# A change to a kernel

A Trainium2 kernel in raw Bass. Each change is traced through the code before it is run; then its result is given, and at the end why.

## The inputs

From the reference program:

~~~python
D_MODEL = 1024
BATCH = 1
SEQ = 1024
DEPTH = 1
CTX_LEN = 256
GRID_W = 64
GLA_HEADS = 4
GLA_DK = 128
GLA_DV = 256
GLA_KW = GLA_HEADS * GLA_DK
GLA_VW = GLA_HEADS * GLA_DV
GATE_RANK = 16
GATE_NORM = 16.0
CHUNK = 64
ROPE_BASE = 10000.0
POOL_WINDOWS = (2, 4, 8, 16)
POOL_GROUPS = 4
POOL_W = D_MODEL
POOL_GW = POOL_W // POOL_GROUPS
EPS = 1e-6
IN_SPLITS = (GLA_KW, GLA_KW, GLA_VW, GLA_VW, GATE_RANK, GATE_RANK, POOL_W, POOL_W, D_MODEL, D_MODEL)
D_IN = 2 * GLA_KW + 2 * GLA_VW + 2 * GATE_RANK + 2 * POOL_W + 2 * D_MODEL
HEAD_DIM = 64
N_HEADS = D_MODEL // HEAD_DIM
N_FOX_HEADS = N_HEADS // 2
N_SB_HEADS = N_HEADS - N_FOX_HEADS
FOX_WIDTH = N_FOX_HEADS * HEAD_DIM
SB_WIDTH = N_SB_HEADS * HEAD_DIM
MIX_WIDTH = FOX_WIDTH + SB_WIDTH
IN_COLS = 3 * FOX_WIDTH + N_FOX_HEADS + 3 * SB_WIDTH
D_FF = ((8 * D_MODEL // 3 + 127) // 128) * 128
CONV_WIDTH = 3
BLOCK_Q = 128
_drawn_inputs = setup_inputs
def setup_inputs(seed=0):
    out = dict(first_inputs(seed))
    for name, value in second_inputs(seed + 1).items():
        if name != "x":
            out[name + "_2"] = value
    return out
def setup_inputs(seed=0):
    import zlib
    import numpy as np
    out = dict(_drawn_inputs(seed))
    spreads = {}
    factors = {'b_mod': 3.776, 'conv_b_2': 5.013}
    for name, (base, spread) in spreads.items():
        noise = np.random.default_rng([zlib.crc32(name.encode()), seed]).standard_normal(out[name].shape)
        drawn = base * np.exp(spread * noise) if base else spread * noise
        out[name] = __import__('jax').numpy.asarray(drawn.astype(out[name].dtype))
    for name, factor in factors.items():
        out[name] = (out[name] * factor).astype(out[name].dtype)
    return out
~~~

## The kernel

This version passes the check below. Parts that the changes do not touch are left out, as marked.

~~~python
import numpy as np
import concourse.bass as bass
from concourse import mybir
F32 = mybir.dt.float32
F32R = mybir.dt.float32r
BF16 = mybir.dt.bfloat16
U8 = mybir.dt.uint8
U16 = mybir.dt.uint16
ALU = mybir.AluOpType
ACT = mybir.ActivationFunctionType
AX = mybir.AxisListType
P = 128
D = 1024
KT = D // P
T = 1024
TT = T // P
TC = 256
NB = 512
EPS = 1e-6
HEADS, DK, DV = 4, 128, 256
# ... lines 21 to 24 left out
POOL_WINDOWS = (2, 4, 8, 16)
LEVELS = (64, 32, 16, 8, 4, 2, 1)
# ... lines 27 to 37 left out
DFF = 2816
FT = DFF // P
R0 = dict(c=0, cc=8, ng=16, bm=24, bgf=48, bgb=52, gg=56, ps=58, ag=66, fg=74, sg=78, fn=82, fin=90, f1=98)
# ... lines 41 to 64 left out
J_ATT = J_FL + 1
# ... lines 66 to 68 left out
FFN_GROUPS = ((0, 8), (8, 8), (16, 6))
class Steps:
# ... lines 71 to 76 left out
    def mark(self, engine, name, ins, turn=None):
        ins.then_inc(self.sems[engine], 1)
        self.n[engine] += 1
        key = (engine, name) if turn is None else (engine, name, turn)
        assert key not in self.at, key
        self.at[key] = (self.n[engine], self.loop.get(engine))
        return ins
    def value(self, engine, name, turn=None):
# ... lines 85 to 88 left out
        if (engine, name) not in table:
# ... lines 90 to 94 left out
        before, per = self.known.get(loop, (0, 1))
        return before + (n - before) + turn * per
    def wait(self, eng, engine, name, turn=None):
        if type(turn) is int and turn < 0:
            return
        eng.wait_ge(self.sems[engine], self.value(engine, name, turn))
    def wait_last(self, eng, engine, names, turn=None):
        self.wait(eng, engine, max(names, key=lambda name: self.value(engine, name, 0)), turn)
    def settle(self, engine, eng):
        eng.sem_inc(self.settled[engine], 1)
        self.n[engine, "settled"] += 1
    def enter(self, engine, name):
        self.loop[engine] = ("loop", engine, name)
        self.before = self.n[engine]
        self.before_settled = self.n[engine, "settled"]
    def leave(self, engine, turns):
        per = self.n[engine] - self.before
        self.at[self.loop[engine]] = (self.before, per)
        self.n[engine] += (turns - 1) * per
        self.n[engine, "settled"] += (turns - 1) * (self.n[engine, "settled"] - self.before_settled)
        self.loop[engine] = None
def program(nc, a, out, known):
    base = (nc.sbuf_base + 511) // 512 * 512
    KB = 1024
    END = 229344 - base
    def sb(name, off, shape, dt=F32):
        return nc.alloc_sbuf_tensor_at(name, shape, dt, offset=base + off)[tuple(slice(None) for _ in shape)]
    H = [sb("H_hi", 0, [P, KT, T], F32R), sb("H_lo", 32 * KB, [P, KT, T], F32R)]
    w_raw = sb("w_raw", 64 * KB, [P, 2, KT, P])
    w_hi = sb("w_hi", 72 * KB, [P, 2, KT, P], F32R)
    w_lo = sb("w_lo", 80 * KB, [P, 2, KT, P], F32R)
    w_third = [sb("w_third_hi", 64 * KB, [P, KT, P], F32R), sb("w_third_lo", 68 * KB, [P, KT, P], F32R)]
    C0 = 88 * KB
    par = sb("par", C0, [P, R0_ROWS + R1_ROWS + R2_ROWS])
    ident = sb("ident", C0 + 1152, [P, P])
    ones = sb("ones", C0 + 1664, [P, P])
# ... lines 131 to 136 left out
    epsc = sb("epsc", C0 + 4128, [P, 1])
    gains = sb("gains", C0 + 4160, [P, KT])
    W0 = C0 + 4608
    def col(name, i=0):
        return par[:, R0[name] + i:R0[name] + i + 1]
    def conv_col(which, i):
        o = R0_ROWS + which * (2 * FT) + i
        return par[:, bass.ds(o, 1)]
    G = [nc.alloc_psum_tensor(f"G{s}", [P, 2 * NB], F32)[:, :] for s in range(2)]
    S2 = nc.alloc_psum_tensor("S2", [P, 2 * NB], F32)[:, :]
    U2 = nc.alloc_psum_tensor("U2", [P, 2 * NB], F32)[:, :]
    U = [U2[:, 0:NB], U2[:, NB:2 * NB]]
# ... lines 149 to 154 left out
    sem = nc.alloc_semaphore
    w_landed = [sem("w_landed0"), sem("w_landed1")]
    w_hi_made, w_ready, gemm_done = sem("w_hi_made"), sem("w_ready"), sem("gemm_done")
    S = Steps(known)
    S.start(nc, ("pe", "act", "dve", "pool"))
    engines = {"pe": nc.tensor, "act": nc.scalar, "dve": nc.vector, "pool": nc.gpsimd}
    def passes(slot, mov, tiles, dst, n_cols=T, late=None):
        return products((w_hi[:, slot], w_lo[:, slot]), mov, tiles, dst, n_cols, late)
    def products(weights, mov, tiles, dst, n_cols, late=None):
        (whi, wlo), (hi, lo) = weights, mov
        halves = [(n, min(NB, n_cols - n * NB)) for n in range((n_cols + NB - 1) // NB)]
# ... lines 166 to 174 left out
    def gemm(j, slot, mov, freed=None, n_cols=T, kt=KT, pair=None, late=None):
        pe = nc.tensor
        pe.wait_ge(w_ready, j + 1)
        if freed:
            S.wait(pe, *freed)
        passes(slot, mov, range(kt), G[slot] if pair is None else pair, n_cols, late).then_inc(gemm_done, 1)
    def load_w(j, slot, src, kt=KT, first=False):
# ... lines 182 to 184 left out
    def split_hi(eng, j, slot, landed, kt=KT, first=False):
# ... lines 186 to 192 left out
    def split_lo(j, slot, kt=KT):
# ... lines 194 to 196 left out
    def split(j, slot, landed, kt=KT):
# ... lines 198 to 201 left out
    def settle(eng, turn=None):
        S.settle({nc.scalar: "act", nc.vector: "dve"}[eng], eng)
# ... lines 204 to 237 left out
    rstd = take("x_rstd", [P, TT])
# ... lines 239 to 274 left out
    SLOTS = len(pre_w)
    ALL_PRE = PRE_JOBS + [("lr", 0)]
# ... lines 277 to 288 left out
    def pre_load(j):
        src, kt = pre_src(*ALL_PRE[j])
# ... lines 291 to 294 left out
    def pre_hi(eng, j):
        kt = pre_src(*ALL_PRE[j])[1]
        hi, raw = pre_w[j % SLOTS][0][:, 0:kt, :], pre_raw[j % SLOTS][:, 0:kt, :]
# ... lines 298 to 302 left out
    def pre_lo(j):
        kt = pre_src(*ALL_PRE[j])[1]
        (hi, lo), raw = (t[:, 0:kt, :] for t in pre_w[j % SLOTS]), pre_raw[j % SLOTS][:, 0:kt, :]
# ... lines 306 to 311 left out
    def pre_gemm(j):
# ... lines 313 to 318 left out
        mov = hc if kind == "ctx" else d_mov if kind == "p" else H
# ... lines 320 to 330 left out
    with nc.Block() as block:
# ... lines 332 to 487 left out
        def _(act):
# ... lines 489 to 491 left out
            def square(k):
# ... lines 493 to 620 left out
        def _(v):
            def do(name, ins):
                S.mark("dve", name, ins)
                S.wait(v, "dve", name)
            def modulation(q):
                S.wait(v, "pe", ("modulation turned", q))
                ms = slice(4 * q, 4 * q + 4)
                bias = par[:, R0["bm"] + 4 * q:R0["bm"] + 4 * q + 4]
# ... lines 629 to 709 left out
            def states(d):
                if d == 0:
                    S.wait(v, "act", "ctx totals")
                for h in range(HEADS):
                    S.wait(v, "pe", ("ctx updates", d, h))
                    far, near = (0, 1) if d == 0 else (1, 0)
# ... lines 716 to 720 left out
            def pool_windows(t):
                g, m, half = t // 2, t % 2, POOL_WINDOWS[t // 2] // 2
# ... lines 723 to 783 left out
        PAIRS = len(LEVELS) + 2
# ... lines 785 to 794 left out
        def row(d, k):
# ... lines 796 to 835 left out
        def _(pe):
# ... lines 837 to 845 left out
            def job(h, i):
                freed = {0: ("act", "gate evac 2", h - 1), 1: ("act", "gate evac 3", h - 1) if h else ("act", "lr"), 2: ("act", "raw k", h),
# ... lines 848 to 1224 left out
        A = [take("A_hi", [P, KT, T], F32R), take("A_lo", [P, KT, T], F32R)]
        X2 = take("x2", [P, KT, T])
        gs, bs = take("tiles_in", [P, 2, T]), take("tiles_made", [P, 2, T])
        a_landed, x2_stored = sem("a_landed"), sem("x2_stored")
        gs_landed = [sem("gs_landed0"), sem("gs_landed1")]
        def tile2(t, k):
            return t[:, bass.ds(k, 1), :].rearrange("p k t -> p (k t)")
        BRANCHES = (("brb", J_BRB, a["w_branch_b"], H), ("bra", J_BRA, a["w_branch_a"], A), ("out", J_OUT, a["w_out"], H))
        def load_pair(j0, w, i, kt=KT):
            for m in range(2):
                load_w(j0 + 2 * i + m, (j0 + m) % 2, slab(w, 2 * i + m), kt)
        def loads_of_8(j0, w, kt=KT, first=0):
            with nc.sync.Fori(first, KT // 2) as i:
                load_pair(j0, w, i, kt)
        def split_pair(j0, i, kt=KT):
            for m in range(2):
                split(j0 + 2 * i + m, (j0 + m) % 2, i + ((j0 + m) // 2 + 1), kt)
        def splits_of(j0, pairs=KT // 2, kt=KT, first=0):
            with nc.gpsimd.Fori(first, pairs) as i:
                split_pair(j0, i, kt)
        def low_parts(j0, first, pairs, kt=KT):
            with nc.gpsimd.Fori(first, pairs) as i:
                for m in range(2):
                    split_lo(j0 + 2 * i + m, (j0 + m) % 2, kt)
        def products_of_8(name, j0, mov, kt=KT, late=None, freed=None):
            for m in range(2):
                gemm(j0 + m, (j0 + m) % 2, mov, freed[m] if freed else None, kt=kt, late=late)
            S.enter("pe", name)
            with nc.tensor.Fori(1, KT // 2) as i:
                for m in range(2):
                    gemm(j0 + 2 * i + m, (j0 + m) % 2, mov, ("dve", f"{name} job {m}", i - 1), kt=kt)
            S.leave("pe", KT // 2)
# ... lines 1257 to 1297 left out
        def _(sp):
            load_pair(J_BRB, a["w_branch_b"], 0)
            sp.wait_ge(gemm_done, J_BRB)
            for k in range(KT):
                sp.dma_start(H[1][:, k, :].bitcast(F32), b_d[k]).then_inc(b_landed[k], 16)
# ... lines 1303 to 1323 left out
        def _(act):
            S.enter("act", "brb")
            with act.Fori(0, KT // 2) as i:
                for m in range(2):
                    k = 2 * i + m
                    S.wait(act, "dve", f"brb job {m}", i - 1)
                    act.dma_start(gs[:, m, :], row(sgb_d, k)).then_inc(gs_landed[m], 16)
                    act.dma_start(tile2(A[1], k).bitcast(F32), row(a_d, k)).then_inc(a_landed, 16)
# ... lines 1332 to 1337 left out
            with act.Fori(0, KT // 2) as i:
                for m in range(2):
                    S.wait(act, "dve", f"mix {m}", i - 1)
                    act.dma_start(gs[:, m, :], row(sga_d, 2 * i + m)).then_inc(gs_landed[m], 16)
# ... lines 1342 to 1346 left out
            for k in range(KT):
                S.wait(act, "dve", "out job", k - 2)
                act.dma_start(gs[:, k % 2, :], a["xT"][k]).then_inc(gs_landed[k % 2], 16)
                S.wait(act, "dve", "out job", k)
                act.dma_start(x2_d[k], X2[:, k, :]).then_inc(x2_stored, 16)
# ... lines 1352 to 1355 left out
        def _(v):
            def do(name, ins):
                S.mark("dve", name, ins)
                return name
# ... lines 1360 to 1362 left out
            with v.Fori(0, KT // 2) as i:
                for m in range(2):
                    k = 2 * i + m
                    S.wait(v, "act", f"a hi {m}", i)
                    do(f"a lo {m}", v.tensor_tensor(tile2(A[1], k), tile2(A[1], k).bitcast(F32), tile2(A[0], k).bitcast(F32), ALU.subtract))
                    v.wait_ge(gemm_done, J_BRB + k + 1)
# ... lines 1369 to 1373 left out
            with v.Fori(0, KT // 2) as i:
                for m in range(2):
                    k = 2 * i + m
                    v.wait_ge(gemm_done, J_BRA + k + 1)
# ... lines 1378 to 1382 left out
                    S.wait(v, "act", f"mix hi {m}", i)
# ... lines 1384 to 1387 left out
            for k in range(KT):
                v.wait_ge(gemm_done, J_OUT + k + 1)
                v.wait_ge(gs_landed[k % 2], 16 * (k // 2) + 16 * (KT + 1))
                S.mark("dve", "out job", v.scalar_tensor_tensor(X2[:, k, :], G[(J_OUT + k) % 2], mod[:, 16 + k, 0:1], gs[:, k % 2, :], ALU.mult, ALU.add), k)
                end = k == KT - 1
                S.wait(v, "act", "out square", k)
                S.mark("dve", "out sum", v.tensor_tensor(bs[:, 0, :] if end else S2, S2, bs[:, 0, :], ALU.add), k)
                S.wait(v, "act", "out scaled square", k)
                S.mark("dve", "out scaled sum", v.tensor_tensor(bs[:, 1, :] if end else U2, U2, bs[:, 1, :], ALU.add), k)
                S.wait(v, "act", "out hi", k)
# ... lines 1398 to 1400 left out
        ROUNDS = 2 * HEADS
# ... lines 1402 to 1425 left out
        ssp = take("square_sums", [P, ROUNDS, TT])
        ss = take("heads_rstd", [P, 2, TT])
        w_in2 = a["w_in_2"]
        o_stored, o_landed = [sem(f"heads_out_stored{k}") for k in range(KT)], [sem(f"heads_out_landed{k}") for k in range(KT)]
        nf_stored, nf_landed, out_stored = sem("forget_sums_stored"), [sem("forget_sums_landed0"), sem("forget_sums_landed1")], [sem("out_stored0"), sem("out_stored1")]
        x2_landed = sem("x2_landed")
# ... lines 1432 to 1468 left out
        for half in range(2):
# ... lines 1470 to 1487 left out
        def _(sp):
# ... lines 1489 to 1492 left out
            sp.wait_ge(gemm_done, J_OUT2)
            for k in EARLY_TILES:
                sp.wait_ge(o_stored[k], 16)
                sp.dma_start(A[1][:, k, :].bitcast(F32), o_d[k]).then_inc(o_landed[k], 16)
            S.wait(sp, "pe", "values", ROUND_GROUPS * (ROUNDS - 1) - 1)
            for k in range(KT):
                sp.dma_start(X2[:, k, :], x2_d[k]).then_inc(x2_landed, 16)
            loads_of_8(J_OUT2, a["w_out_2"], first=1)
        @block.gpsimd
        def _(g):
            for j in (J_FL, J_ATT, J_ATT + 1):
                split(j, j % 2, j // 2 + 1)
            for j in range(J_ATT + 2, J_OUT2 + 2):
                S.wait(g, "act", "w high", j)
                g.tensor_tensor(w_lo[:, j % 2], w_raw[:, j % 2], w_hi[:, j % 2].bitcast(F32), ALU.subtract).then_inc(w_ready, 1)
# ... lines 1508 to 1510 left out
        def _(pe):
            FL_FIRST = 5
            pe.wait_ge(w_ready, J_FL + 1)
            S.wait(pe, "dve", "out job", KT - 2)
            S.wait(pe, "dve", "out lo", FL_FIRST - 1)
            def forget_logits(tiles):
                for t in tiles:
                    if t == KT - 1:
                        S.wait(pe, "dve", "out lo", KT - 1)
# ... lines 1520 to 1531 left out
            S.wait(pe, "dve", "out lo", KT - 2)
            forget_logits(range(FL_FIRST, KT)).then_inc(gemm_done, 1)
# ... lines 1534 to 1536 left out
            def piece(q, p):
                h, part = divmod(p, 3)
                j, half = J_ATT + 3 * q + h // 2, h % 2
                bank = FIRST_BANKS[h] if q == 0 else J
                if part == 0:
                    if half == 0:
                        pe.wait_ge(w_ready, j + 1)
# ... lines 1544 to 1553 left out
                elif part == 2:
                    mm.then_inc(gemm_done, 1)
            def scores(g):
# ... lines 1557 to 1561 left out
                elif tile_of(g - 2)[0] == "f":
                    S.wait(pe, "dve", "first", g - 2)
# ... lines 1564 to 1574 left out
            def turned(g):
                S.wait(pe, "act" if tile_of(g)[0] == "f" else "dve", "made", g)
                for c, b0, n in GROUP_AT[g]:
                    S.wait(pe, *U_FREE[U_AT["p", c] - 2])
                    bank = bank_of_u(("p", c))
                    for b in range(n):
                        mm = pe.transpose(bank[:, b * P:(b + 1) * P], pr[g % 2][:, (b0 + b) * P:(b0 + b + 1) * P], ident)
                    S.mark("pe", "turned", mm, c)
# ... lines 1583 to 1597 left out
            def v_turned(r):
                for half in range(2):
                    S.wait(pe, "dve", "evac", 6 * r + 4 + half)
# ... lines 1601 to 1636 left out
            def early(k):
                pe.wait_ge(w_ready, J_OUT2 + k + 1)
                if k == 0:
                    for t in EARLY_TILES:
                        S.wait(pe, "dve", "heads lo", t)
                    S.wait(pe, "dve", "first", STEPS - 1)
# ... lines 1643 to 1647 left out
            def late(k, tiles, first, last):
# ... lines 1649 to 1657 left out
            S.wait(pe, "dve", "sb diagonals")
            S.mark("pe", "sb spread", over_features(halves_of(S2), bs[:, 0, :]))
            S.wait(pe, "dve", "heads lo", LATE)
            late(0, [LATE], False, True).then_inc(gemm_done, 1)
# ... lines 1662 to 1664 left out
            for k in range(1, KT):
                early(k)
                S.wait(pe, "dve", "out2 late", k - 1)
                late(k, range(HEADS), True, True).then_inc(gemm_done, 1)
        @block.scalar
        def _(act):
            S.wait(act, "pe", "out summed")
# ... lines 1672 to 1689 left out
            def w_high(j):
                act.wait_ge(w_landed[j % 2], 16 * (j // 2 + 1 - J_GLA // 2))
                act.wait_ge(gemm_done, j - 1)
# ... lines 1693 to 1706 left out
            def v_copied(r):
                v = SETS[r % 2][3]
                S.wait(act, "pe", "values", ROUND_GROUPS * (r - 1) - 1)
                for half in range(2):
                    S.wait(act, "pe", "v turned", 2 * r + half)
                    S.mark("act", "v copied", act.activation(v[:, 4 * half:4 * half + 4, :], blocks_of(bank_of_u(("v", 2 * r + half)), 4), ACT.Copy), 2 * r + half)
            def probs_copied(g):
                for c, _, n in GROUP_AT[g]:
                    S.wait(act, "pe", "turned", c)
                    S.wait(act, "pe", "values", c - 2)
                    S.mark("act", "p copied", act.activation(pT[c % 2][:, 0:n, :], blocks_of(bank_of_u(("p", c)), n), ACT.Copy), c)
            def not_taken(g):
                w = (g % TT + 1) * P
                S.wait(act, "pe", "z", g)
                S.wait(act, "dve", "first", g - 2)
                S.mark("act", "not", act.activation(nots[g % 2][:, 0:w], Z[g % 2][:, 0:w], ACT.Sigmoid, scale=-1.0), g)
            def taken(g):
                w = (g % TT + 1) * P
                S.wait(act, "pe", "turned", last_group(g - 2))
                S.mark("act", "taken", act.activation(pr[g % 2][:, 0:w], Z[g % 2][:, 0:w], ACT.Sigmoid), g)
            def probs(g):
                p = pr[g % 2][:, 0:(g % TT + 1) * P]
                S.wait(act, "dve", "first", g)
                n = g % TILES
                S.mark("act", "made", act.activation(p, p, ACT.Exp, scale=-1.0, bias=mn[:, g % 2, :], accum_out=rs[:, n:n + 1]), g)
            def squares(r, part):
                S.wait(act, "dve", "out", 4 * r + 3)
                for t in range(4 * part, 4 * part + 4):
                    if (r, t) != (0, 0):
                        S.wait(act, "act", "square", TT * r + t - 1)
                    S.mark("act", "square", act.activation(dump, ON[:, t, :], ACT.Square, accum_out=ssp[:, r, t:t + 1]), TT * r + t)
            def outT(r):
# ... lines 1739 to 1741 left out
                for half in range(2):
                    S.wait(act, "pe", "out turned", 2 * r + half)
# ... lines 1744 to 1746 left out
            for s in range(-TILES - SHIFT, STEPS + 1):
# ... lines 1748 to 1772 left out
                if 0 <= s < STEPS:
                    if X[r % 2] == "s" and m == 4:
                        if r == 0:
                            act.wait_ge(nf_stored, 16)
                        S.wait(act, "dve", "first", s - m - TT - 1)
                        act.dma_start(fsum[0], nf_d[r:r + 1, :].to_broadcast([P, T])).then_inc(nf_landed[0], 16)
                    if X[r % 2] == "f" and m == 1:
                        S.wait(act, "dve", "first", s - m - 1)
                        act.dma_start(fsum[1], nf_d[r:r + 1, :].to_broadcast([P, T])).then_inc(nf_landed[1], 16)
                    if r and m in (2, 3):
                        if m == 2:
                            outT(r - 1)
                            for half in range(2):
                                S.wait(act, "act", "outT", 2 * r - 2 + half)
# ... lines 1787 to 1797 left out
            S.wait(act, "dve", "heads squares")
            S.mark("act", "heads root", act.activation(ss, ss, ACT.Sqrt, scale=2.0 / D, bias=epsc))
            S.wait(act, "pe", "sb spread")
# ... lines 1801 to 1803 left out
            for k in range(KT):
                S.wait(act, "dve", "out2 job", k)
                S.wait(act, "dve", "out2 sum", k - 1)
# ... lines 1807 to 1809 left out
        def _(v):
            def do(name, ins, turn=None):
                S.mark("dve", name, ins, turn)
                return name
# ... lines 1814 to 1832 left out
            v.wait_ge(gemm_done, J_FL + 1)
# ... lines 1834 to 1841 left out
            def evac(q, h):
                m, half = divmod(h, 2)
                if m == 0:
                    S.wait(v, "pe", "v turned", 2 * q - 1)
# ... lines 1846 to 1851 left out
                if half == 0:
                    S.wait(v, "pe", "half", 6 * q + h)
                else:
                    v.wait_ge(gemm_done, J_ATT + 3 * q + m + 1)
# ... lines 1856 to 1872 left out
            def chain(g):
# ... lines 1874 to 1876 left out
                if x == "f":
# ... lines 1878 to 1880 left out
                    S.wait(v, "pe", "turned", last_group(g - 2))
                    S.wait(v, "pe", "z", g)
                    do("first", v.tensor_tensor_reduce(out=p, in0=fsum[hh][:, 0:w], in1=Z[g % 2][:, 0:w], scale=1.0, scalar=1e30,
                                                       op0=ALU.add, op1=ALU.min, accum_out=mn[:, g % 2, :]), g)
# ... lines 1885 to 1889 left out
                    do("first", v.tensor_tensor_scan(left[:, T - w:T][:, ::-1], n_[:, 0:w][:, ::-1], n_[:, 0:w], 1.0, ALU.mult, ALU.bypass), g)
# ... lines 1891 to 1893 left out
            def out_of(g4):
# ... lines 1895 to 1897 left out
                if g4 % 4 == 0 and r:
                    S.wait(v, "pe", "out turned", 2 * r - 1)
                    S.wait(v, "act", "square", TT * r - 1)
# ... lines 1901 to 1907 left out
            def heads_low(k, src):
                S.wait(v, "act", "heads hi", k)
                do("heads lo", v.tensor_tensor(A[1][:, k, :], src, A[0][:, k, :].bitcast(F32), ALU.subtract), k)
            def normed(k):
# ... lines 1912 to 1941 left out
            S.wait(v, "act", "square", TT * ROUNDS - 1)
            do("heads squares", v.tensor_reduce(ss, ssp.rearrange("p (i x) t -> p x t i", x=2), AX.X, ALU.add))
            heads_low(LATE, OT)
            S.wait(v, "act", "heads root")
# ... lines 1946 to 1948 left out
                diagonals(name, bs[:, x, :], ss[:, x, :])
            S.wait(v, "act", "sb spread")
            do("out2 zero", v.memset(S2, 0.0))
            me("out2 zero")
            S.wait(v, "pe", "fox spread")
            for k in range(KT):
                if k >= 2:
                    normed(k)
                S.wait(v, "pe", "out2 early", k)
                if k:
                    me("out2 job", k - 1)
                do("out2 early", v.tensor_tensor(bs[:, 0, :], E[k % 2], gs[:, 1, :], ALU.mult), k)
                me("out2 early", k)
                me("x2 normed", k)
                do("out2 with sb", v.tensor_tensor(X2[:, k, :], X2[:, k, :], bs[:, 0, :], ALU.add), k)
                me("out2 with sb", k)
                if k == 0:
                    S.wait(v, "act", "fox spread")
                v.wait_ge(gemm_done, J_OUT2 + k + 1)
                do("out2 late", v.tensor_tensor(bs[:, 0, :], G[0], gs[:, 0, :], ALU.mult), k)
                me("out2 late", k)
                do("out2 job", v.tensor_tensor(X2[:, k, :], X2[:, k, :], bs[:, 0, :], ALU.add), k)
                S.wait(v, "act", "out2 square", k)
                do("out2 sum", v.tensor_tensor(S2, S2, bs[:, 1, :], ALU.add), k)
                me("out2 sum", k)
                S.wait(v, "act", "out2 hi", k)
                do("out2 lo", v.scalar_tensor_tensor(H[1][:, k, :], X2[:, k, :], par[:, R0["fn"] + k:R0["fn"] + k + 1], H[0][:, k, :].bitcast(F32), ALU.mult, ALU.subtract), k)
            do("out2 squares", v.tensor_copy(bs[:, 0, :], S2))
# ... lines 1977 to 1982 stand in the diff
                yield g, f0, nf, j, j + 2 * nf
# ... lines 1984 to 2010 stand in the diff
                for m in range(2):
                    if g == 0:
                        if m == 0:
                            S.wait(pe, "dve", "out2 lo", KT - 2)
                        gemm(up + m, (up + m) % 2, H, ("dve", "out2 late", KT - 1), late=("dve", "out2 lo", KT - 1))
                        if m == 0:
                            S.wait(pe, "dve", "out2 squares")
                            S.mark("pe", "out2 summed", over_features(halves_of(S2), bs[:, 0, :]))
                    else:
# ... lines 2020 to 2055 stand in the diff
                    with act.Fori(0, KT // 2) as i:
# ... lines 2057 to 2068 stand in the diff
                            S.mark("act", f"up{g} silu", act.activation(gs[:, 0, :], gs[:, 0, :], ACT.Silu))
# ... lines 2070 to 2146 stand in the diff
                act.wait_ge(S.settled[engine], S.n[engine, "settled"])
    return S.at
def slabs(w, cols, r0=0, kt=KT):
    return np.stack([w[r0:r0 + kt * P, c:c + P].reshape(kt, P, P).transpose(1, 0, 2) for c in cols])
def layout(inputs):
    one = {n: np.asarray(v) for n, v in inputs.items()}
    one |= {n: v[0] for n, v in one.items() if n not in ("c_ctx", "final_norm_g", "final_norm_g_2")}
    rows = [one[n].reshape(-1, P) for n in ("c", "c_ctx", "norm_g", "b_mod", "b_gate_f", "b_gate_b", "gla_norm_g", "pool_scale",
                                            "attn_norm_g_2", "fox_out_g_2", "sb_out_g_2", "ffn_norm_g_2", "final_norm_g_2", "final_norm_g",
                                            "conv_b_2")] + [one["conv_w_2"].reshape(-1, P)]
    eight = range(0, D, P)
    return {
        "xT": one["x"].T.reshape(KT, P, T),
        "ctxT": one["ctx"].T.reshape(KT, P, TC).transpose(1, 0, 2),
        "par": np.concatenate(rows).T,
        "w_mod": one["w_mod"].reshape(KT, P, 6, NB).transpose(2, 1, 0, 3),
        "w_in": slabs(one["w_in"], IN_COLS),
        "w_pool": np.concatenate([slabs(one["w_pool"][g], (0, P), kt=2) for g in range(4)]),
        "w_gate_up_f": one["w_gate_up_f"],
        "w_gate_up_b": one["w_gate_up_b"],
        "w_branch_a": slabs(one["w_branch_a"], eight),
        "w_branch_b": slabs(one["w_branch_b"], eight),
        "w_out": slabs(one["w_out"], eight),
        "w_in_2": slabs(one["w_in_2"], ATT_COLS),
# ... lines 2171 to 2177 stand in the diff
    j = i[:, None]
    levels = np.stack([((j // (2 * s)) == (i // (2 * s))) & ((j % (2 * s) < s) != (i % (2 * s) < s)) for s in LEVELS], 1)
    nf = DK // 4
    freqs = np.power(np.float32(10000.0), -np.arange(nf, dtype=np.float32) / nf).astype(np.float32)
    pos = np.where(i[:, None] < DK // 2, (t // GRID_W)[None], (t % GRID_W)[None]).astype(np.float32)
    angle = (pos * freqs[i % nf][:, None]).astype(np.float32).astype(np.float64)
    sign = np.where(i % (2 * nf) < nf, -1.0, 1.0)[:, None]
    half = np.array([1, 2, 4, 8])[:, None]
    count = np.clip(t + half, 0, T) - np.clip(t - half, 0, T)
    inv = np.broadcast_to((1.0 / count)[:, None, :], (4, P, T))
    mask = np.where(i[None, :] > j, np.float32(1e30), 0.0)
    strict = np.where(i[None, :] >= j, np.float32(-1e30), 0.0)
    words = np.ascontiguousarray(np.stack([np.eye(P), mask, strict], 1).astype(np.float32)).view(np.uint32)
    bits = ((words + 0x7FFF + ((words >> 16) & 1)) >> 16).astype(np.uint16)
    return {
        "identity": np.eye(P, dtype=np.float32),
        "bf16_bits": bits,
        "levels": levels.astype(np.uint8),
        "cos": np.cos(angle).astype(np.float32),
        "sin": (np.sin(angle) * sign).astype(np.float32),
        "inv_count": np.ascontiguousarray(inv).astype(np.float32),
    }
def kernel(**inputs):
    import concourse.bacc as bacc
    from concourse.bass_utils import run_bass_kernel_spmd as run
    arrays = {n: np.ascontiguousarray(value) for n, value in [*layout(inputs).items(), *constants().items()]}
    def write_down(known):
        nc = bacc.Bacc("TRN2", target_bir_lowering=False, num_devices=1)
# ... lines 2206 to 2211 left out
~~~

## The check

Each version is built for the chip and then run in the instruction-level simulator with its race detector on. The run must end, and the outputs must be finite and agree with the reference within bounds. A version can fail by a data race, a semaphore race, a deadlock, NaN or inf, wrong values, a read of memory that it has not written, or a refusal by the build. The simulator fills memory that was never written with NaN and refuses most reads of bytes that still belong to an earlier tile.

## Change 1, to the kernel above

~~~diff
--- before.py
+++ after.py
@@ -1977,6 +1977,23 @@
         w_up, w_down = a["w_up_2"], [a[f"w_down_2_{g}"] for g in range(len(FFN_GROUPS))]
         FFN_DOWN_PARITY = J_FFN % 2
         rN = gains
+        LAST = len(FFN_GROUPS) - 1
+        LAST_F = FFN_GROUPS[LAST][1] - 1
+        ROWS = range(LAST_F + 1)
+        AHEAD = 3
+        row_raw = [sb("down_raw_a", W0 + 56 * KB, [P, 2, D]), sb("down_raw_h", 32 * KB, [P, 4, D])]
+        product = sb("last_product", W0 + (32 + 4 * LAST_F) * KB, [P, T])
+        fin_row = sb("final_row", 16 * KB, [P, D])
+        yr = [sb("y_rows0", 20 * KB, [P, D]), sb("y_rows1", 24 * KB, [P, D])]
+        xr = [sb("x_rows0", 56 * KB, [P, D]), sb("x_rows1", 60 * KB, [P, D])]
+        orow = [sb("out_rows0", 48 * KB, [P, D]), sb("out_rows1", 52 * KB, [P, D])]
+        rows_landed, fin_landed = [sem(f"down_rows_landed{f}") for f in ROWS], sem("final_row_landed")
+        PAIRS = [S2, U2, G[1]]
+        halves = (slice(0, NB), slice(NB, D))
+        def w_row(f):
+            return [t[:, 6 + f, :] for t in A] if f < 2 else [t[:, f - 2, :] for t in H]
+        def raw_row(f):
+            return row_raw[0][:, f, :] if f < 2 else row_raw[1][:, f - 2, :]
         def ffn_jobs():
             j = J_FFN
             for g, (f0, nf) in enumerate(FFN_GROUPS):
@@ -1984,27 +2001,51 @@
                 j += 2 * nf + KT
         @block.sync
         def _(sp):
-            for g, f0, nf, up, down in ffn_jobs():
-                with sp.Fori(0, nf) as f:
+            def load_up(first, end):
+                with sp.Fori(first, end) as f:
                     for m in range(2):
                         load_w(up + 2 * f + m, (up + m) % 2, slab(w_up, 2 * f + (2 * f0 + m)))
-                loads_of_8(down, w_down[g], nf)
+            def load_row(f):
+                sp.dma_start(raw_row(f), w_down[LAST][f]).then_inc(rows_landed[f], 16)
+            for g, f0, nf, up, down in ffn_jobs():
+                if g < LAST:
+                    load_up(0, nf)
+                    loads_of_8(down, w_down[g], nf)
+                else:
+                    load_up(0, 1)
+                    sp.wait_ge(gemm_done, up)
+                    load_row(0)
+                    load_row(1)
+                    load_up(1, nf)
+                    S.wait(sp, "pe", "up last half")
+                    for f in ROWS[2:]:
+                        load_row(f)
+                    sp.wait_ge(gemm_done, down)
+                    sp.dma_start(fin_row, a["final_row"]).then_inc(fin_landed, 16)
             for t in range(TT):
                 for h in range(2):
                     S.wait(sp, ("act", "dve")[h], f"staged {t}")
-                sp.dma_start(out[0, t * P:(t + 1) * P, :], (gs, bs)[t % 2][:, 1, :]).then_inc(out_stored[t % 2], 16)
-            for s in range(2):
-                sp.wait_ge(out_stored[s], 16 * TT // 2)
+                    sp.dma_start(out[0, t * P:(t + 1) * P, halves[h]], orow[t % 2][:, halves[h]]).then_inc(out_stored[t % 2], 16)
+            for n in range(2):
+                sp.wait_ge(out_stored[n], 16 * TT)
         @block.gpsimd
         def _(g_):
+            def row_low(f):
+                S.wait(g_, "act", f"row hi {f}")
+                S.mark("pool", f"row lo {f}", g_.tensor_tensor(w_row(f)[1], raw_row(f), w_row(f)[0].bitcast(F32), ALU.subtract))
             for g, f0, nf, up, down in ffn_jobs():
                 if g == 0:
                     split_pair(up, 0)
-                low_parts(up, 0 if g else 1, nf)
-                last = g == len(FFN_GROUPS) - 1
-                low_parts(down, 0, 1 if last else KT // 2, nf)
-                if last:
-                    splits_of(down, kt=nf, first=1)
+                if g < LAST:
+                    low_parts(up, 0 if g else 1, nf)
+                    low_parts(down, 0, KT // 2, nf)
+                else:
+                    low_parts(up, 0, 1)
+                    row_low(0)
+                    row_low(1)
+                    low_parts(up, 1, nf)
+                    for f in ROWS[2:]:
+                        row_low(f)
         @block.tensor
         def _(pe):
             for g, f0, nf, up, down in ffn_jobs():
@@ -2020,36 +2061,79 @@
                         pair = (up + m) % 2
                         gemm(up + m, pair, H, ("dve", f"down{g - 1} job {(pair - FFN_DOWN_PARITY) % 2}", KT // 2 - 1))
                 S.enter("pe", f"up{g}")
-                with pe.Fori(1, nf) as f:
+                with pe.Fori(1, nf if g < LAST else nf - 1) as f:
                     for m in range(2):
                         gemm(up + 2 * f + m, (up + m) % 2, H, ("dve", f"up{g} normed {m}", f - 1))
-                S.leave("pe", nf)
-                S.wait(pe, "dve", f"up{g} lo", nf - 2)
-                products_of_8(f"down{g}", down, A, nf, late=("dve", f"up{g} lo", nf - 1),
-                              freed=[("dve", f"up{g} normed {m}", nf - 1) for m in range(2)])
-            for t in range(TT):
-                for h in range(2):
-                    if t:
-                        S.wait(pe, ("act", "dve")[h], f"staged {t - 1}")
-                    for b in range(4):
-                        k = 4 * h + b
-                        if (t, k) == (0, 0):
-                            S.wait(pe, "dve", "down2 scaled 0", KT // 2 - 1)
-                        if (t, k) == (0, KT - 1):
-                            S.wait(pe, "dve", "down2 scaled 1", KT // 2 - 1)
-                        mm = pe.transpose(U[h][:, b * P:(b + 1) * P], X2[:, k, t * P:(t + 1) * P], ident)
-                    S.mark("pe", f"out turned {t} {h}", mm)
-                if t == 0:
-                    S.wait(pe, "dve", "down2 squares")
-                    for c in range(TT):
-                        mm = pe.matmul(G[0][:, c:c + 1], bs[:, 0, c * P:(c + 1) * P], ones[:, 0:1], start=True, stop=True)
-                    S.mark("pe", "down2 summed", mm)
+                S.leave("pe", nf if g < LAST else nf - 1)
+                if g < LAST:
+                    S.wait(pe, "dve", f"up{g} lo", nf - 2)
+                    products_of_8(f"down{g}", down, A, nf, late=("dve", f"up{g} lo", nf - 1),
+                                  freed=[("dve", f"up{g} normed {m}", nf - 1) for m in range(2)])
+            gemm(down - 2, up % 2, H, ("dve", f"up{LAST} normed 0", LAST_F - 1))
+            pe.wait_ge(w_ready, down)
+            S.wait(pe, "dve", f"up{LAST} normed 1", LAST_F - 1)
+            slot = (up + 1) % 2
+            parts = (w_hi[:, slot], w_lo[:, slot])
+            for k in range(KT):
+                for w, mov, first, end in ((parts[0], H[0], k == 0, False), (parts[0], H[1], False, False), (parts[1], H[0], False, k == KT - 1)):
+                    for n in range(2):
+                        mm = pe.matmul(G[slot][:, halves[n]], w[:, k, :], mov[:, k, halves[n]], start=first, stop=end)
+                if k == 3:
+                    S.mark("pe", "up last half", mm)
+            mm.then_inc(gemm_done, 1)
+            def rows(t, fs, ns=(0, 1)):
+                for f in fs:
+                    for x, w in ((0, 0), (0, 1), (1, 0)):
+                        for n in ns:
+                            mm = pe.matmul(PAIRS[t % 3][:, halves[n]], A[x][:, f, t * P:(t + 1) * P], w_row(f)[w][:, halves[n]],
+                                           start=f == 0 and x + w == 0, stop=f == LAST_F and x == 1)
+                            if f == LAST_F and x == 1:
+                                S.mark("pe", f"rows {t} {n}", mm)
+            def turned(t):
+                S.wait(pe, *(("act", f"x rows {t - 1}") if t else ("dve", "up last normed 1")))
+                for k in range(KT):
+                    mm = pe.transpose(G[0][:, k * P:(k + 1) * P], X2[:, k, t * P:(t + 1) * P], ident)
+                S.mark("pe", f"turned {t}", mm)
+            S.wait(pe, "dve", f"up{LAST} lo", LAST_F - 1)
+            S.wait(pe, "dve", "up last normed 0")
+            for f in ROWS[:-1]:
+                S.wait(pe, "pool", f"row lo {f}")
+                for t in range(AHEAD):
+                    rows(t, [f])
+            turned(0)
+            S.wait(pe, "pool", f"row lo {LAST_F}")
+            S.wait(pe, "dve", "up last lo")
+            for t in range(AHEAD):
+                rows(t, [LAST_F])
+            for t in range(1, AHEAD):
+                turned(t)
+                if t == 1:
+                    S.wait(pe, "dve", "y 0 1")
+                rows(AHEAD, ROWS[2 * t - 2:2 * t])
+            turned(AHEAD)
+            rows(AHEAD, ROWS[4:])
+            for t in range(AHEAD + 1, TT):
+                S.wait(pe, "dve", f"y {t - 3} 1")
+                if t < TT - 1:
+                    rows(t, ROWS[:3])
+                    turned(t)
+                    rows(t, ROWS[3:])
+                else:
+                    rows(t, ROWS[:3], [0])
+                    turned(t)
+                    rows(t, ROWS[3:], [0])
+                    rows(t, ROWS, [1])
         @block.scalar
         def _(act):
             S.wait(act, "pe", "out2 summed")
             S.mark("act", "out2 root", act.activation(bs[:, 1, :], S2, ACT.Sqrt, scale=1.0 / D, bias=epsc))
             def next_high(j0, i, m):
                 split_hi(act, j0 + 2 * i + (m + 2), (j0 + m) % 2, i + ((j0 + m) // 2 + 2))
+            def row_high(f):
+                act.wait_ge(rows_landed[f], 16)
+                S.mark("act", f"row hi {f}", act.activation(w_row(f)[0], raw_row(f), ACT.Copy))
+            def tap(name, m, k):
+                S.mark("act", f"{name} tap {m}", act.activation(gs[:, m, :], bs[:, 0, :], ACT.Identity, bias=conv_col(0, k), scale=conv_col(3, k)))
             act.wait_ge(w_ready, J_FFN + 2)
             for g, f0, nf, up, down in ffn_jobs():
                 if g:
@@ -2057,12 +2141,15 @@
                         for m in range(2):
                             next_high(up - KT, i, m)
                     S.wait(act, "dve", f"down{g - 1} job 1", KT // 2 - 1)
+                if g == LAST:
+                    row_high(0)
+                    row_high(1)
                 S.enter("act", f"up{g}")
-                with act.Fori(0, nf) as f:
+                with act.Fori(0, nf if g < LAST else nf - 1) as f:
                     for m in range(2):
                         S.wait(act, "dve", f"up{g} normed {m}", f)
                         settle(act, f)
-                        S.mark("act", f"up{g} tap {m}", act.activation(gs[:, m, :], bs[:, 0, :], ACT.Identity, bias=conv_col(0, f + (f0 + m * FT)), scale=conv_col(3, f + (f0 + m * FT))))
+                        tap(f"up{g}", m, f + (f0 + m * FT))
                         next_high(up, f, m)
                         if m == 0:
                             S.wait(act, "dve", f"up{g} conv 0", f)
@@ -2070,77 +2157,115 @@
                     S.wait(act, "dve", f"up{g} act", f)
                     settle(act, f)
                     S.mark("act", f"up{g} hi", act.activation(tile2(A[0], f), tile2(A[1], f).bitcast(F32), ACT.Copy))
-                S.leave("act", nf)
-                if g == len(FFN_GROUPS) - 1:
-                    S.enter("act", "down2")
-                    with act.Fori(0, KT // 2) as i:
-                        for m in range(2):
-                            S.wait(act, "dve", f"down2 job {m}", i)
-                            settle(act, i)
-                            S.mark("act", f"down2 square {m}", act.activation(bs[:, m, :], tile2(X2, 2 * i + m), ACT.Square))
-                    S.leave("act", KT // 2)
-            S.wait(act, "pe", "down2 summed")
-            S.mark("act", "down2 root", act.activation(rN, G[0][:, 0:TT], ACT.Sqrt, scale=1.0 / D, bias=epsc))
-            S.wait(act, "dve", "down2 rstd")
+                S.leave("act", nf if g < LAST else nf - 1)
+            S.wait(act, "dve", "up last normed 0")
+            tap("up last", 0, FT - 1)
+            S.wait(act, "dve", "up last conv 0")
+            S.mark("act", "up last silu", act.activation(gs[:, 0, :], gs[:, 0, :], ACT.Silu))
+            row_high(2)
+            row_high(3)
+            S.wait(act, "dve", "up last normed 1")
+            tap("up last", 1, 2 * FT - 1)
+            row_high(4)
+            row_high(5)
+            S.wait(act, "dve", "up last act")
+            S.mark("act", "up last hi", act.activation(A[0][:, LAST_F, :], product, ACT.Copy))
+            def x_rows(t):
+                S.wait(act, "pe", f"turned {t}")
+                if t >= 2:
+                    S.wait(act, "dve", f"y {t - 2} 1")
+                S.mark("act", f"x rows {t}", act.activation(xr[t % 2], G[0], ACT.Copy))
+            x_rows(0)
             for t in range(TT):
-                S.wait(act, "pe", f"out turned {t} 0")
-                if t >= 2:
-                    act.wait_ge(out_stored[t % 2], 16 * (t // 2))
-                S.mark("act", f"staged {t}", act.activation((gs, bs)[t % 2][:, 1, 0:NB], U[0], ACT.Identity, scale=rN[:, t:t + 1]))
+                if t + 1 < TT:
+                    x_rows(t + 1)
+                for h in range(2):
+                    S.wait(act, "dve", f"y {t} {h}")
+                    S.mark("act", f"square {t} {h}", act.activation(gs[:, h, 0:NB], yr[t % 2][:, halves[h]], ACT.Square, accum_out=ss[:, h, t:t + 1]))
+                    S.wait(act, "act", f"square {t} {h}")
+                    if h == 0:
+                        S.mark("act", f"first half {t}", act.activation(ssp[:, 0, t:t + 1], ss[:, 0, t:t + 1], ACT.Identity, scale=1.0 / D, bias=epsc))
+                S.wait(act, "act", f"first half {t}")
+                S.mark("act", f"root {t}", act.activation(rN[:, t:t + 1], ss[:, 1, t:t + 1], ACT.Sqrt, scale=1.0 / D, bias=ssp[:, 0, t:t + 1]))
+                S.wait(act, "dve", f"rstd {t}")
+                S.mark("act", f"staged {t}", act.activation(orow[t % 2][:, halves[0]], orow[t % 2][:, halves[0]], ACT.Identity, scale=rN[:, t:t + 1]))
         @block.vector
         def _(v):
             def do(name, ins):
                 S.mark("dve", name, ins)
                 return name
+            def normed_u(name, m, pair):
+                do(f"{name} normed {m}", v.tensor_tensor(bs[:, 0, :], pair, bs[:, 1, :], ALU.mult))
+            def near(name, m, k):
+                y = gs[:, m, :]
+                do(f"{name} near {m}", v.scalar_tensor_tensor(y[:, 1:T], bs[:, 0, 0:T - 1], conv_col(2, k), y[:, 1:T], ALU.mult, ALU.add))
+            def conv(name, m, k):
+                y = gs[:, m, :]
+                do(f"{name} conv {m}", v.scalar_tensor_tensor(y[:, 2:T], bs[:, 0, 0:T - 2], conv_col(1, k), y[:, 2:T], ALU.mult, ALU.add))
             S.wait(v, "act", "out2 root")
             do("out2 rstd", v.reciprocal(bs[:, 1, :], bs[:, 1, :]))
             S.wait(v, "dve", "out2 rstd")
             for g, f0, nf, up, down in ffn_jobs():
                 S.enter("dve", f"up{g}")
-                with v.Fori(0, nf) as f:
+                with v.Fori(0, nf if g < LAST else nf - 1) as f:
                     for m in range(2):
                         k = f + (f0 + m * FT)
-                        y, u = gs[:, m, :], bs[:, 0, :]
                         v.wait_ge(gemm_done, up + 2 * f + m + 1)
                         if m == 0:
                             S.wait(v, "dve", f"up{g} act", f - 1)
                         else:
                             S.wait(v, "dve", f"up{g} conv 0", f)
-                        do(f"up{g} normed {m}", v.tensor_tensor(u, G[(up + m) % 2], bs[:, 1, :], ALU.mult))
+                        normed_u(f"up{g}", m, G[(up + m) % 2])
                         S.wait(v, "act", f"up{g} tap {m}", f)
-                        do(f"up{g} near {m}", v.scalar_tensor_tensor(y[:, 1:T], u[:, 0:T - 1], conv_col(2, k), y[:, 1:T], ALU.mult, ALU.add))
+                        near(f"up{g}", m, k)
                         S.wait(v, "dve", f"up{g} near {m}", f)
-                        do(f"up{g} conv {m}", v.scalar_tensor_tensor(y[:, 2:T], u[:, 0:T - 2], conv_col(1, k), y[:, 2:T], ALU.mult, ALU.add))
+                        conv(f"up{g}", m, k)
                     S.wait(v, "act", f"up{g} silu", f)
                     S.wait(v, "dve", f"up{g} conv 1", f)
                     do(f"up{g} act", v.tensor_tensor(tile2(A[1], f).bitcast(F32), gs[:, 0, :], gs[:, 1, :], ALU.mult))
                     S.wait(v, "act", f"up{g} hi", f)
                     do(f"up{g} lo", v.tensor_tensor(tile2(A[1], f), tile2(A[1], f).bitcast(F32), tile2(A[0], f).bitcast(F32), ALU.subtract))
-                S.leave("dve", nf)
-                last = g == len(FFN_GROUPS) - 1
-                if last:
-                    do("down2 zero", v.memset(S2, 0.0))
-                S.enter("dve", f"down{g}")
-                with v.Fori(0, KT // 2) as i:
-                    for m in range(2):
-                        k = 2 * i + m
-                        v.wait_ge(gemm_done, down + k + 1)
-                        do(f"down{g} job {m}", v.tensor_tensor(tile2(X2, k), tile2(X2, k), G[(down + m) % 2], ALU.add))
-                        if last:
-                            S.wait(v, "act", f"down2 square {m}", i)
-                            do(f"down2 sum {m}", v.tensor_tensor(S2, S2, bs[:, m, :], ALU.add))
-                            do(f"down2 scaled {m}", v.tensor_scalar(tile2(X2, k), tile2(X2, k), par[:, bass.ds(k + R0["fin"], 1)], None, ALU.mult))
-                            S.wait(v, "dve", f"down2 scaled {m}", i)
-                S.leave("dve", KT // 2)
-            do("down2 squares", v.tensor_copy(bs[:, 0, :], S2))
-            S.wait(v, "act", "down2 root")
-            do("down2 rstd", v.reciprocal(rN, rN))
-            S.wait(v, "dve", "down2 rstd")
+                S.leave("dve", nf if g < LAST else nf - 1)
+                if g < LAST:
+                    S.enter("dve", f"down{g}")
+                    with v.Fori(0, KT // 2) as i:
+                        for m in range(2):
+                            k = 2 * i + m
+                            v.wait_ge(gemm_done, down + k + 1)
+                            do(f"down{g} job {m}", v.tensor_tensor(tile2(X2, k), tile2(X2, k), G[(down + m) % 2], ALU.add))
+                    S.leave("dve", KT // 2)
+            for m in range(2):
+                k = (m + 1) * FT - 1
+                v.wait_ge(gemm_done, down - 1 + m)
+                S.wait(v, "dve", *(("up last conv 0",) if m else (f"up{LAST} act", LAST_F - 1)))
+                normed_u("up last", m, G[(up + m) % 2])
+                S.wait(v, "act", f"up last tap {m}")
+                near("up last", m, k)
+                S.wait(v, "dve", f"up last near {m}")
+                conv("up last", m, k)
+            S.wait(v, "act", "up last silu")
+            S.wait(v, "dve", "up last conv 1")
+            do("up last act", v.tensor_tensor(product, gs[:, 0, :], gs[:, 1, :], ALU.mult))
+            S.wait(v, "act", "up last hi")
+            do("up last lo", v.tensor_tensor(A[1][:, LAST_F, :], product, A[0][:, LAST_F, :].bitcast(F32), ALU.subtract))
             for t in range(TT):
-                S.wait(v, "pe", f"out turned {t} 1")
-                if t >= 2:
-                    v.wait_ge(out_stored[t % 2], 16 * (t // 2))
-                do(f"staged {t}", v.tensor_scalar((gs, bs)[t % 2][:, 1, NB:D], U[1], rN[:, t:t + 1], None, ALU.mult))
+                y, o_t = yr[t % 2], orow[t % 2]
+                S.wait(v, "act", f"x rows {t}")
+                for h in range(2):
+                    S.wait(v, "pe", f"rows {t} {h}")
+                    if t >= 2:
+                        S.wait(v, "act", f"square {t - 2} {h}")
+                    do(f"y {t} {h}", v.tensor_tensor(y[:, halves[h]], PAIRS[t % 3][:, halves[h]], xr[t % 2][:, halves[h]], ALU.add))
+                    if t == 0 and h == 0:
+                        v.wait_ge(fin_landed, 16)
+                    if t >= 2 and h == 0:
+                        v.wait_ge(out_stored[t % 2], 32 * (t // 2))
+                    S.wait(v, "dve", f"y {t} {h}")
+                    do(f"scaled {t} {h}", v.tensor_tensor(o_t[:, halves[h]], y[:, halves[h]], fin_row[:, halves[h]], ALU.mult))
+                S.wait(v, "act", f"root {t}")
+                do(f"rstd {t}", v.reciprocal(rN[:, t:t + 1], rN[:, t:t + 1]))
+                S.wait(v, "dve", f"rstd {t}")
+                do(f"staged {t}", v.tensor_scalar(o_t[:, halves[1]], o_t[:, halves[1]], rN[:, t:t + 1], None, ALU.mult))
         @block.scalar
         def _(act):
             for engine in ("act", "dve"):
@@ -2171,7 +2296,9 @@
         "forget_bias_2": one["forget_bias_2"].reshape(S_HEADS, 1),
         "w_out_2": slabs(one["w_out_2"], eight),
         "w_up_2": slabs(one["w_up_2"], [f * P + m * DFF for f in range(FT) for m in range(2)]),
-    } | {f"w_down_2_{g}": slabs(one["w_down_2"], eight, f0 * P, nf) for g, (f0, nf) in enumerate(FFN_GROUPS)}
+        "final_row": np.broadcast_to(one["final_norm_g_2"], (P, D)),
+        f"w_down_2_{len(FFN_GROUPS) - 1}": one["w_down_2"][FFN_GROUPS[-1][0] * P:].reshape(-1, P, D),
+    } | {f"w_down_2_{g}": slabs(one["w_down_2"], eight, f0 * P, nf) for g, (f0, nf) in enumerate(FFN_GROUPS[:-1])}
 def constants():
     t = np.arange(T)
     i = np.arange(P)
~~~

### Trace

1. The diff, hunk by hunk.
 - Names: LAST=2, LAST_F=5, ROWS 0..5. Overlay tensors `down_raw_a`, `down_raw_h`, `last_product`, `final_row`, `y_rows`, `x_rows`, `out_rows`; seven semaphores; PAIRS=[S2,U2,G[1]].
 - sync: group 2 loads six down rows and `final_row`; the store is split in halves.
 - gpsimd: `row_low` for six rows replaces the down low parts.
 - tensor: up loop of 5 turns, last two up jobs outside it, then `rows` and `turned`.
 - scalar: `row_high`, straight-line last tile, x copies, squares, root, staging.
 - vector: the same last tile, then y, scaled, rstd, staged.
 - layout: `final_row` and a [6,128,1024] `w_down_2_2`.

2. Bytes. H_hi tile k is at 4k KB and H_lo tile k at 32+4k KB. `final_row` is H_hi 4, y rows are H_hi 5 and 6, out rows are H_lo 4 and 5, x rows are H_lo 6 and 7. `down_raw_h` is H_lo 0..3, and `w_row(2..5)` is H_hi/H_lo 0..3. `down_raw_a` at W0+56 KB is A_lo 6 and 7, and `last_product` at W0+52 KB is A_lo 5, if A_hi starts at W0. The lines that set where `take` starts are left out. None of these overlays overlap apart from the intended in-place raw/low pairs.

3. Are A tiles 6 and 7 free when rows 0 and 1 land? Down1 read them with nf=8. `sp.wait_ge(gemm_done, up)` needs jobs 0..up-1, the last down1 job included. Scalar writes A_hi 6 only after `rows_landed[0]`, so it inherits that order. Group 2 uses tiles 0..5 only.

4. Weight jobs. up..up+11 are the up jobs and down=up+12. Scalar's `next_high(up-KT,...)` gives highs to up-6..up+1. Five turns of `next_high(up,f,m)` give up+2..up+11, and no down job is prepared. gpsimd gives lows to up, up+1, then rows 0 and 1, then up+2..up+11. The tensor loop runs jobs up+2..up+9, then `gemm(down - 2` is up+10, freed by `normed 0` turn 4, the reader of job up+8 in the same bank pair. The last job waits `w_ready` >= down and `normed 1` turn 4. Its increment brings gemm_done to down. The vector waits down-1 and down match these two jobs.

5. Can rows 0 and 1 block the pipeline? gpsimd waits `row hi 0`, scalar waits the landing, sync waits gemm_done=up, and tensor's down1 jobs need only lows issued before. Sync's `load_up(0, 1)` before that wait needs only earlier raw slots released. No cycle.

6. Are H tiles 0..3 overwritten while the last job reads them? `up last half` is on the product w_lo × H[0], k=3, n=1, the last of the k<=3 products. The Trainium skill's tensor engine page states that matmuls complete in program order, so H_hi and H_lo 0..3 are finished. Rows 2..5 then land in H_lo, and `row_high` writes H_hi only after landing. `final_row` waits gemm_done=down; x, y and out rows follow `turned` or `rows`, all after the last job in tensor order.

7. Last tile values. Columns: m=0 gives k=21 and m=1 gives 43, equal to `FT - 1` and `2 * FT - 1`. normed 0 waits `up2 act` turn 4; tap 0 waits normed 0; near 0 waits tap 0; conv 0 waits near 0; silu waits conv 0. normed 1 waits conv 0, so bs[:,0] is free (tap 0 was met by near 0). Product waits silu and conv 1. Scalar copies product to A_hi 5; vector `up last lo` waits that and works in place. Each read-after-write has its wait.

8. Which G does the row accumulation take? rows(2,[0]) writes G[1] after `up last normed 0` only, and turned(0) writes G[0] after `normed 1`. That is safe if up is odd: normed 0 then reads G[1]. If up were even, G[1] would be written under normed 1. Groups 0 and 1 use 24 jobs each, so up has the parity of J_FFN; attention has 3 jobs × 8 rounds and out2 has 8, so J_FFN has the parity of J_ATT = J_FL+1. brb, bra and out add 8 each. J_GLA and the jobs between it and J_BRB are in left-out lines. The count `j // 2 + 1 - J_GLA // 2` fits an even J_GLA, and an even number of jobs after it gives an odd J_FFN. The parity stays a likely reading, not a printed fact.

9. Row products. lhsT is A[x][:, f, 128 tokens] and the moving operand is [128, 512] of row f, giving tokens × features in one bank. Three products per f cover hi·hi, hi·lo, lo·hi. Start occurs once per bank, at f=0, and no other group opens there. `rows t n` marks at f=5, x=1, the last product of that bank. Rows f<=4 wait `up2 lo` turn 4 and `row lo f`; f=5 waits `row lo 5` and `up last lo`. For t=7 the [0] half and then [1] half close separate banks, and vector reads bank 0 while tensor writes bank 1.

10. PSUM reuse. t=3 reuses S2 after `y 0 1`; t=4 reuses U2 after `y 1 1`; t=5 reuses G[1] after `y 2 1`; t=7 after `y 4 1`. turned(t) waits `x rows t-1`, the only reader of G[0].

11. Hang test. x_rows(1) needs turned 1, which needs x rows 0. Scalar t=0 then needs `y 0 h` (rows 0, x rows 0) and rstd 0. x_rows(2) needs turned 2 and `y 0 1`; turned 2 comes after x rows 1 and rows(3,[0,1]), which needs `y 0 1`. turned(3) needs x rows 2. At t=5, rows wait `y 2 1`, which needs rows 2, x rows 2 and square 0. x rows 5 needs turned 5 and y 3 1, whose rows 3 were issued before. At t=7, scalar's x_rows(7) runs in its t=6 trip and needs turned 7, behind `y 4 1`, already reachable. Nothing circular.

12. Buffers in the tail. y of t waits square t-2 in the same half; the vector's own earlier read precedes it behind self waits. xr of t waits `y t-2 1`. orow of t=2 waits out_stored[0] >= 32, exactly two stores of 16; t=6 waits 96; the end waits 128 = four tiles × 32. The next stores on that semaphore depend on `staged`, behind this wait, so no foreign increments fill it. Half 0 is staged by scalar after `rstd t`, which counts past `scaled t 0`; half 1 by vector after the same.

13. Norm arithmetic. ss halves are sums of squares per token; first half is ss0/D+eps; root adds ss1/D. The reciprocal multiplies y·final gain. `final_row` comes from final_norm_g_2, and R0 `fin`=90 is that same row block. X2 is no longer scaled before transposing, which matches. ss was used beside bs and X2 in the passing phase; ssp was filled while X2 landed. Their exact offsets are left out.

14. Operands. gpsimd touches SBUF only; vector y has one PSUM input; F32R matmul operands are written as F32R by scalar, gpsimd or vector; transposes use F32 data and identity. DFF-2048=768=6·128, so the new array has six rows. Removed waits on `down2 scaled`, `down2 squares` and `down2 summed` belonged to code that is gone; X2's last writer is down1, counted before `up last normed 1`.

15. No fault follows from the printed lines. The riskiest access is rows(2,[0]) into G[1]; `S.wait(pe, "dve", "up last normed 0")` closes it for an odd J_FFN. The in-place H overwrite is closed by `up last half`. The remaining doubt is that parity and the start of A. The forecast is a pass.

Verdict before the run: it passes the check (chance of passing: 82 in 100).

### Result

The version passed the check. It also gave the right result on a Trainium2 chip.

## Why change 1 passed

A near version failed with a data race:

~~~text
PsumBankConflict: PSUM bank conflict (core 0): PE WRITE(S2) and the earlier DVE READ(S2) both use PSUM bank 4, partitions 0-31, and nothing orders them: the earlier instruction is DVE instruction #1243 and engine PE is only synchronized with DVE instructions through #1242.
Prior Instruction I-18303 : DVE TensorTensor wait:S[pe_steps]>=758 out=[dt.float32@y_rows0_15600_set:[[1024, 128], [1, 512]]] in=[dt.float32@S2_set:[[1024, 128], [1, 512]], dt.float32@x_rows0_15602_set:[[1024, 128], [1, 512]]] op=AluOpType.add  update:S[dve_steps]++1
[cut]
~~~

From that version to this one:

~~~diff
--- before.py
+++ after.py
@@ -2108,4 +2108,6 @@
             for t in range(1, AHEAD):
                 turned(t)
+                if t == 1:
+                    S.wait(pe, "dve", "y 0 1")
                 rows(AHEAD, ROWS[2 * t - 2:2 * t])
             turned(AHEAD)
~~~

The tightest place is the fourth token tile. `PAIRS[t % 3]` returns tile 3 to S2, where tile 0's sums still wait for the vector engine. `S.wait(pe, "dve", "y 0 1")` stands before the first `rows(AHEAD, ...)`. The vector engine issues `y 0 0`, `scaled 0 0`, then `y 0 1`, so that one count covers both halves of S2.

Without it, `turned(1)` waits only `x rows 0` and `turned(2)` only `x rows 1`, and neither implies any y. The first tensor wait that does is in `turned(3)`: `x rows 2` waits `y 0 1`, but tile 3 has already written S2 by then.

The message fits. The earlier instruction adds S2 and `x_rows0` into `y_rows0`. By the printed order, vector #1243 is `y 0 0`, and #1242 is `up last lo`, the tensor engine's last direct vector wait. Bank 4 is likely the first half of S2.

The deciding rule is that a PSUM bank may not be written by one engine while another reads it in the same quadrant. The message and the skill page on PSUM both give it. The new wait cannot hang: `rows 0 1` and `turned 0` are issued before it, and the load of `final_row` waits only gemm_done=down. The near version on a chip: not run.

The trace in hindsight. Step 10 decided it: "t=3 reuses S2 after `y 0 1`", with step 11 showing that the wait closes no cycle. Step 15 ranks rows(2,[0]) into G[1] as riskiest, while the near version broke at the S2 reuse that step 10 had closed.

One count in step 1 is false: the tensor engine's `Fori(1, nf - 1)` runs four turns, f = 1 to 4, and not five. Step 4 has the jobs right, up+2 to up+9, so the verdict does not rest on the slip. 

Step 8 inferred the parity of J_FFN from left-out lines. The simulator pass supports an odd value, since an even one would leave `rows(2, [0])` unordered with `up last normed 1` on G[1]. Step 2 assumed that A_hi starts at W0, and step 13 left the offsets of ss and ssp open. The pass shows no harm from either, without printing the numbers.

To carry over. When row products rotate through three PSUM pairs and one tile is started ahead, check that its first matmul waits for the last vector read of the pair it reuses. A wait on the scalar copy of another bank does not imply that read, unless a wait of the scalar engine before that copy already implies it.
